# A change to a kernel

A Trainium2 kernel in raw Bass. Each change is traced through the code before it is run; then its result is given, and at the end why.

## The inputs

From the reference program:

~~~python
D_MODEL = 1024
BATCH = 1
SEQ = 256
DEPTH = 2
CTX_LEN = 256
GRID_W = 64
HEAD_DIM = 64
ROPE_BASE = 10000.0
EPS = 1e-6
CHUNK = 128
D_RET = D_MODEL // 2
D_MLSTM = D_MODEL // 2
H_RET = D_RET // HEAD_DIM
H_MLSTM = D_MLSTM // HEAD_DIM
CONV_W = 3
AB_IN = 4 * D_RET + 4 * D_MLSTM + 4 * H_MLSTM
AB_SPLITS = tuple(int(s) for s in np.cumsum([D_RET] * 4 + [D_MLSTM] * 4))
H_ATTN = D_MODEL // HEAD_DIM
H_KV = 4
GQA_G = H_ATTN // H_KV
WINDOW = 128
BLK = 128
ATTN_IN = D_MODEL + 2 * H_KV * HEAD_DIM
D_FF = ((8 * D_MODEL // 3 + 255) // 256) * 256
N_MIXERS = 2
N_LAYERS_A = (DEPTH + 1) // 2
N_LAYERS_B = DEPTH // 2
N_MOD = 6
MLA_HEADS = 16
Q_LORA = 512
KV_LORA = 256
QK_NOPE = 64
QK_ROPE = 32
V_HEAD = 64
ROPE_THETA = 10000.0
Q_BLOCK = 128
MASK_VALUE = -1e30
GDN_HEADS = 8
GDN_DK = 128
GDN_DV = 128
CONV_K = 4
CHUNK_2 = 64
D_FF_2 = 2816
N_EXPERTS = 8
TOP_K = 2
D_FF_EXPERT = 1408
MLA_IN = Q_LORA + KV_LORA + QK_ROPE
_drawn_inputs = setup_inputs
def setup_inputs(seed=0):
    out = dict(first_inputs(seed))
    for name, value in second_inputs(seed + 1).items():
        if name != "x":
            out[name + "_2"] = value
    return out
def setup_inputs(seed=0):
    import zlib
    import numpy as np
    out = dict(_drawn_inputs(seed))
    spreads = {}
    factors = {'norm_w': 3.653,
     'ret_norm_w': 6.27,
     'mlstm_conv_b': 8.0,
     'mlstm_norm_w': 8.0,
     'attn_q_norm_w': 8.0,
     'attn_k_norm_w': 8.0,
     'attn_sink': 8.0,
     'norm_mix_2': 2.932,
     'mla_q_norm_2': 7.936,
     'mla_kv_norm_2': 3.218,
     'gdn_out_norm_2': 10.787,
     'norm_ffn_2': 8.0}
    for name, (base, spread) in spreads.items():
        noise = np.random.default_rng([zlib.crc32(name.encode()), seed]).standard_normal(out[name].shape)
        drawn = base * np.exp(spread * noise) if base else spread * noise
        out[name] = __import__('jax').numpy.asarray(drawn.astype(out[name].dtype))
    for name, factor in factors.items():
        out[name] = (out[name] * factor).astype(out[name].dtype)
    return out
~~~

## The kernel

This version passes the check below. Parts that the changes do not touch are left out, as marked.

~~~python
import math
from contextlib import ExitStack, contextmanager
import concourse.bass as bass
from concourse import mybir
F32 = mybir.dt.float32
I32 = mybir.dt.int32
ALU = mybir.AluOpType
ACT = mybir.ActivationFunctionType
X = mybir.AxisListType.X
P = 128
D = 1024
KD = D // P
L = 256
T2 = 512
EPS = 1e-6
HD = 64
# ... lines 17 to 56 left out
class Count:
    def __init__(self):
        self.n, self.i, self.per = 0, None, 0
    def next(self):
        self.n += 1
        return self.n if self.i is None else self.i * self.per + self.n
    def ahead(self, k):
        return self.n - k if self.i is None else self.i * self.per + (self.n - k)
    def place(self, places):
        assert self.i is None or self.per % places == 0
        return (self.n - 1) % places
# ... lines 68 to 70 left out
        before = {}
# ... lines 72 to 78 left out
def build(nc, A, out, stop=99):
    ctx = ExitStack()
    with ctx:
# ... lines 82 to 101 left out
        xT = at(room(KD * T2), KD, T2)
        h0 = room(KD * T2)
        hT = at(h0, KD, T2)
# ... lines 105 to 114 left out
        rstd = at(room(T2), T2)
# ... lines 116 to 124 left out
        def const(name, rows=(0, P)):
            a, w = CONST[name]
            return at(const0 + a, w, rows=rows)
        ident = const("ident")
# ... lines 129 to 140 left out
        banks = ctx.enter_context(nc.psum_tensor("banks", [P, 8, 512], F32))
        PS = [banks[:, i, :] for i in range(8)]
# ... lines 143 to 150 left out
        def col(name, first=0, n=None):
            g, r, m = col_at[name]
            n = m - first if n is None else n
            return pack_cols[:, g, r + first:r + first + n]
        s = {}
        for name in (
            "const_loaded", "vectors_loaded", "x_loaded", "phase_loaded", "rows_loaded", "packs_turned", "packs_copied",
            "cond_ready", "x_turned", "x_copied", "panel_used", "ada_ready", "ada_taken", "gain_ready",
            "square_ready", "sum_ready", "mean_ready", "rstd_ready", "scaled", "h_ready",
# ... lines 160 to 162 left out
            "gates_split", "moved_ready", "moved_taken", "picks_ready", "most_ready", "acc_ready", "acc_step", "rows_ready", "out_stored",
            "strip_exped", "strip_made", "mix_rows_made", "mix_rows_stored", "floor_cleared", "floor_moved", "mix_cols_ready",
# ... lines 165 to 171 stand in the diff
            "g_scaled", "g_final_turned", "g_final",
            "tok_turned", "tok_copied", "sum_cleared",
# ... lines 174 to 185 left out
        xin = work(0, 4, D)
# ... lines 187 to 334 left out
        def _(sp):
            panels = Count()
            def load(k, n, halves):
                m = panels.next()
                place = panels.place(NSLOT)
                if panels.i is not None or panels.n > NSLOT:
                    sp.wait_ge(s["panel_used"], panels.ahead(NSLOT))
                dst = slot(place, k, n)
                for ks, ns, src in halves:
                    sp.dma_start(dst[:, ks, ns], src).then_inc(panel_loaded[place], 16)
# ... lines 345 to 370 left out
            for j, name in enumerate(("x", "ctx")):
                sp.dma_start(work(2 * j * D, 2, D), A[name].rearrange("a (t p) n -> p (a t) n", p=P)).then_inc(s["x_loaded"], 16)
# ... lines 373 to 375 left out
            if stop >= 1:
# ... lines 377 to 381 left out
                def spread_ctx(h):
                    sp.dma_start(mix_ctx[h], mix_rows[h:h + 1, 0:768].to_broadcast([P, 768])).then_inc(mix_loaded[h], 16)
                def spread_lat(h):
                    sp.dma_start(mix_lat[h][:, 0:768], mix_rows[h:h + 1, 768:1536].to_broadcast([P, 768])).then_inc(mix_loaded[8 + h], 16)
                    for d in range(2):
                        sp.dma_start(mix_lat[h][:, 768 + d * T2:768 + d * T2 + L],
                                     mix_rows[h:h + 1, 1536 + d * L:1792 + d * L].to_broadcast([P, L])).then_inc(mix_loaded[8 + h], 16)
# ... lines 389 to 423 left out
            if stop >= 8:
                gu = A["moe_w_gate_up_2"][0].rearrange("e (k p) n -> p (e k) n", p=P)
                dn = A["moe_w_down_2"][0].rearrange("e (k p) n -> p (e k) n", p=P)
                def load_expert(k, n, parts):
# ... lines 428 to 431 left out
                    for ks, src in parts:
                        sp.dma_start(dst[:, ks, :], src).then_inc(panel_loaded[place], 16)
                for e in range(NE):
                    for q in range(3):
                        w = T2 if q < 2 else 3 * P
                        for first in (0, FE):
                            load_expert(8, w, [(slice(k, k + 4), gu[:, e * KD + k:e * KD + k + 4, first + q * T2:first + q * T2 + w])
                                               for k in (0, 4)])
                    for q in range(2):
                        for parts in ((0, 3, 6), (6, 9, 11)):
                            load_expert(parts[2] - parts[0], T2,
                                        [(slice(a - parts[0], z - parts[0]), dn[:, e * KE + a:e * KE + z, q * T2:(q + 1) * T2])
                                         for a, z in zip(parts, parts[1:])])
            fin = work(0, 2, D)
            sp.wait_ge(s["final_copied"], 4)
            sp.dma_start(out.rearrange("a (t p) n -> p (a t) n", p=P), fin).then_inc(s["out_stored"], 16)
            sp.wait_ge(s["out_stored"], 16)
        @block.tensor
# ... lines 450 to 457 stand in the diff
                ins = nc.tensor.matmul(o, lhsT, rhs, start=start, stop=stop)
                if fresh[0]:
# ... lines 460 to 462 left out
            def turn(o, i):
                n = i.partition_size()
                return nc.tensor.transpose(o, i, ident[0:n, 0:n])
            def panel(k, n, beside=False):
                m = c["panels"]
# ... lines 468 to 470 left out
                if m.i is not None:
# ... lines 472 to 478 left out
            def await_(name, stream):
                pe.wait_ge(s[name], c[stream].next())
# ... lines 481 to 484 left out
            def ada(cond):
# ... lines 486 to 490 left out
                for j in range(2):
                    for k in range(8):
                        by = conds[:, cond + j, k:k + 1].to_broadcast([P, 32])
# ... lines 494 to 496 left out
            def ada_sum(nconds, acc=acc_t):
                m = c["panels"]
# ... lines 499 to 504 left out
                for j in range(nconds):
                    for a in range(4):
# ... lines 507 to 521 stand in the diff
                pending[:] = [parts]
            def block_ready(k):
                if pending:
                    pe.wait_ge(s["h_ready"], c["h"].n - pending[0] * (7 - k))
                    if k == 7:
                        pending.clear()
            def out_item():
                n = c["out"].next()
                if c["out"].i is not None or n > 2:
                    pe.wait_ge(s["out_taken"], c["out"].ahead(2))
                return PS[6 + c["out"].place(2)]
            def project_out(width, taken=None, steps=0, by="att_taken", src=hT):
                for n in range(2):
                    w = panel(8, 512)
                    for b in range(4):
                        bank = out_item()
                        for k in range(8):
                            if taken is not None and n == 0 and b == 0:
# ... lines 540 to 547 left out
            def project(w, lhs_cols, width, kb=8, src=None, rows=(0, P)):
                src = hT if src is None else src
# ... lines 550 to 555 left out
            def project_tok(w, tile, cols, width, kb=8, src=None):
                src = hT if src is None else src
# ... lines 558 to 652 left out
            for g, pack in enumerate(PACKS):
                n = sum(x for _, x in pack)
                last = turn(PS[6][:, g * P:g * P + n], pack_rows[0:n, g, :])
            last.then_inc(s["packs_turned"], 1)
            pe.wait_ge(s["x_loaded"], 32)
            for k in range(8):
                if k >= 4:
                    pe.wait_ge(s["x_copied"], k - 3)
                for t in range(4):
                    last = turn(PS[k % 4][:, t * P:(t + 1) * P], xin[:, t, k * P:(k + 1) * P])
# ... lines 663 to 666 left out
            pe.wait_ge(s["x_copied"], 8)
            if stop >= 1:
# ... lines 669 to 674 stand in the diff
                for n, kind in enumerate("fftfffft"):
                    w = panel(8, 512)
                    for b in range(4):
# ... lines 678 to 681 left out
                        if n == 2:
                            if b == 0:
                                pe.wait_ge(s["proj_taken"], 9)
                            for i in (b, 4 + b):
                                bank = proj_item()
                                nc.tensor.matmul(bank[:, 0:L], const("rot"), qk[:, i, 0:L], start=True, stop=True)\
# ... lines 688 to 721 left out
                def ret_sums(p):
                    pe.wait_ge(s["ret_squared"], p + 1)
                    nc.tensor.matmul(PS[6][0:12, :], const("half_sums")[:, 6 - 2 * p:18 - 2 * p], ret_sq[p % 2],
                                     start=False, stop=False, skip_group_check=True).then_inc(s["ret_summed"], 1)
# ... lines 726 to 745 left out
                pe.wait_ge(s["proj_taken"], c["proj"].n)
# ... lines 747 to 769 left out
                for k in range(8):
# ... lines 771 to 774 left out
                    for d in range(2):
                        for j in range(2):
                            g = 32 * (2 * j + d)
                            last = nc.tensor.matmul(bank[j * HD:(j + 1) * HD, d * L:(d + 1) * L],
                                                    ident[:, g + p:g + p + 1].to_broadcast([P, HD]),
                                                    inv_rows[:, half * L:(half + 1) * L], start=True, stop=True)
                    last.then_inc(s["y_spread"], 1)
                await_("rstd_ready", "root")
                for p in range(4):
                    head_rows(root_rows, 4 + 2 * p, p, proj_item())
                for p in range(4):
                    pe.wait_ge(s["y_squared"], p + 1)
                    last = nc.tensor.matmul(PS[4][0:12, :], const("half_sums")[:, 6 - 2 * p:18 - 2 * p], y_sq[:, p, :],
                                            start=False, stop=False, skip_group_check=True)
                last.then_inc(s["y_summed"], 1)
                await_("rstd_ready", "root")
                for p in range(4):
                    head_rows(root_rows, 4 + 2 * p, p, proj_item())
# ... lines 793 to 798 stand in the diff
                    if step < N:
                        if step >= 2:
# ... lines 801 to 813 left out
                            pe.wait_ge(s["att_taken"], first + n - 1)
                        weigh(n, PS[2 + n % 2]).then_inc(s["att_out"], 1)
# ... lines 816 to 821 stand in the diff
                    for b in range(4):
                        project(w, slice(b * P, (b + 1) * P), L)
                def square_sum(b):
# ... lines 825 to 830 left out
                    nc.tensor.matmul(o, const("halves"), i, start=True, stop=True).then_inc(s["proj_ready"], 1)
# ... lines 832 to 842 left out
                for b in range(10):
                    bank = proj_item()
                    i = a_q[:, b, :] if b < 8 else a_k2[:, b - 8, 0:L]
                    nc.tensor.matmul(bank[:, 0:L], const("rot"), i, start=True, stop=True).then_inc(s["proj_ready"], 1)
                await_("dve_for_pe", "dve")
                def score(n, bank):
                    for j in range(2):
                        r = slice(j * HD, (j + 1) * HD)
# ... lines 851 to 853 left out
                def turns_of(n, j, bank):
                    for t in range(4):
                        last = turn(bank[:, t * P:(t + 1) * P], a_prob[:, n % 3, j, t * P:(t + 1) * P])
                    return last
                def weigh(n, bank):
                    for t in range(4):
                        for j in range(2):
                            last = nc.tensor.matmul(bank[j * HD:(j + 1) * HD, 0:P], a_v[:, t, (n // 4) * HD:(n // 4 + 1) * HD],
                                                    a_turn[:, n % 2, j, t * P:(t + 1) * P], start=t == 0, stop=t == 3)
                    return last
                attention(16, 0, score, turns_of, weigh)
# ... lines 865 to 873 stand in the diff
                    project(w, slice(b * P, (b + 1) * P), L)
                w = panel(8, 288)
# ... lines 876 to 878 left out
                for first, blocks in ((0, 4), (4, 2)):
                    bank = proj_item()
                    for k in range(blocks):
                        await_("square_ready", "sq")
                        last = nc.tensor.matmul(bank[:, 0:L], const("ones"), a_sq[:, first + k, :], start=k == 0, stop=k == blocks - 1)
                    last.then_inc(s["proj_ready"], 1)
                bank = proj_item()
                pe.wait_ge(s["proj_taken"], c["proj"].n - 3)
                nc.tensor.matmul(bank[64:96, 0:L], const("rot32", (64, 96)), m_kr[64:96, :], start=True, stop=True)\
# ... lines 888 to 923 left out
                def turns_of_m(n, j, bank):
                    v = a_prob[:, n % 3, j, :]
                    turn(bank[:, 0:P], v[:, L:L + P])
                    turn(bank[:, P:L], v[:, 0:P])
                    return turn(bank[:, L:L + P], v[:, P:L])
                def weigh_m(n, bank):
                    for t, a, z in ((0, 0, L), (1, P, L)):
                        for j in range(2):
                            h = 2 * n + j
                            v = a_turn[:, n % 2, j, 0:L] if t == 0 else a_turn[:, n % 2, j, L:L + P]
                            last = nc.tensor.matmul(bank[j * HD:(j + 1) * HD, a:z], m_v[:, t, h * HD:(h + 1) * HD], v,
                                                    start=t == 0, stop=t == 1)
                    return last
                attention(8, 16, score_m, turns_of_m, weigh_m)
# ... lines 938 to 946 stand in the diff
                for j in range(2):
                    for k in range(8):
                        block_ready(k)
                        last = mm(bank[0:8, j * L:(j + 1) * L], w[:, k, 8 * j:8 * j + 8], hT[:, k, 0:L], k == 0, k == 7)
                last.then_inc(s["proj_ready"], 1)
                for n in range(6):
                    w = panel(8, 512)
                    for b in range(4):
                        project(w, slice(b * P, (b + 1) * P), L)
                        if (n, b) == (4, 3):
                            for q in range(2):
                                bank = proj_item()
                                for h in range(8):
# ... lines 960 to 963 left out
                                    last = nc.tensor.matmul(bank[0:8, 0:L], const("pick_row")[:, 7 - h:15 - h], g_sq[:, 8 * q + h, :],
# ... lines 965 to 979 left out
                for h in range(8):
# ... lines 981 to 984 left out
                    elif h in (4, 5):
                        pe.wait_ge(s["proj_taken"], c["proj"].n - 1)
# ... lines 987 to 1073 left out
                pe.wait_ge(s["proj_taken"], c["proj"].n)
# ... lines 1075 to 1110 left out
                            .then_inc(s["scan_ready"], 1)
                final_turn(4)
# ... lines 1113 to 1118 stand in the diff
                    for k in range(8):
                        block_ready(k)
                        last = mm(PS[7][:, t * NE:(t + 1) * NE], hT[:, k, t * P:(t + 1) * P], rw[:, k, :], k == 0, k == 7)
                last.then_inc(s["pe_for_dve"], 1)
                for n in range(4):
                    for b in range(4):
                        k = (n % 2) * 4 + b
                        last = turn(PS[n][:, b * P:(b + 1) * P], hT[:, k, (n // 2) * P:(n // 2 + 1) * P])
                    last.then_inc(s["tok_turned"], 1)
                await_("dve_for_pe", "dve")
                for t in range(2):
                    last = turn(PS[7][0:8, 128 + t * P:128 + (t + 1) * P], r_comb[:, t, :])
                last.then_inc(s["pe_for_dve"], 1)
                await_("dve_for_pe", "dve")
                for t in range(2):
                    turn(PS[7][:, 8 * t:8 * t + 8], r_row[:, 2, t * P:(t + 1) * P])
                turn(PS[7][0:1, 16:24], r_row[:, 1, L - 1:L]).then_inc(s["pe_for_dve"], 1)
# ... lines 1136 to 1184 left out
                def put_back(e, moved):
                    pe.wait_ge(s["moved_taken"], moved)
# ... lines 1187 to 1199 left out
                with pe.If(most <= CAP):
# ... lines 1201 to 1204 left out
                    for e in range(NE):
# ... lines 1206 to 1228 left out
                        for m in range(2):
                            bank = moved_item()
                            for first, end in ((0, 6), (6, KE)):
                                w = panel(end - first, T2)
                                if m == 0 and first == 0:
                                    pe.wait_ge(s["moved_taken"], c["moved"].n - (2 if e < NE - 1 else 1))
# ... lines 1235 to 1248 left out
                with pe.Else():
# ... lines 1250 to 1255 left out
                    for e in range(NE):
                        for q in range(6):
# ... lines 1258 to 1264 left out
                            for bank, w in ((PS[pl], both[0]), (PS[2 + pl], both[1])):
                                for b in range(nb):
                                    f = (2 * (q % 2) + b) * P
                                    for k in range(8):
                                        last = mm(bank[:, b * L:(b + 1) * L], w[:, k, f:f + P], hT[:, k, 0:L], k == 0, k == 7)
# ... lines 1270 to 1277 left out
                                    last = mm(bank[:, 0:L], of(k)[:, b * P:(b + 1) * P], e_act[:, k, :], k == 0, k == KE - 1)
                                last.then_inc(s["out_ready"], 1)
# ... lines 1280 to 1285 stand in the diff
                    n = 2 * t + half
                    for b in range(4):
                        last = turn(PS[n][:, b * P:(b + 1) * P], hT[:, half * 4 + b, t * P:(t + 1) * P])
                    last.then_inc(s["x_turned"], 1)
# ... lines 1290 to 1296 stand in the diff
                dve.wait_ge(s["dve_step"], c["step"].next())
            def await_(name, stream):
                dve.wait_ge(s[name], c[stream].next())
# ... lines 1300 to 1302 left out
            def scale(o, i, by, plus=None, op1=ALU.add):
                if plus is None:
                    return V.tensor_scalar(o, i, by, None, ALU.mult)
                return V.tensor_scalar(o, i, by, plus, ALU.mult, op1)
            def stt(o, a, sc, b, op0=ALU.mult, op1=ALU.add):
                return V.scalar_tensor_tensor(out=o, in0=a, scalar=sc, in1=b, op0=op0, op1=op1)
            def tt(o, a, b, op=ALU.mult):
                return V.tensor_tensor(o, a, b, op)
            def ada_steps(cond, nconds, acc, first, end):
                w = slot(c["panels"].place(NSLOT), 8, 512)
                for k in range(first, end):
                    if k:
                        dve.wait_ge(s["acc_step"], c["astep"].n)
# ... lines 1316 to 1326 left out
            def ada_acc(cond, nconds, acc=acc_t):
# ... lines 1328 to 1335 left out
                for k in range(8):
                    for j in range(nconds):
# ... lines 1338 to 1340 left out
                        else:
                            last = stt(acc[:, j, :], w[:, k, :], cc, acc[:, j, :])
                        if k < 7:
                            last.then_inc(s["acc_step"], 1)
                            c["astep"].next()
                    if k < 7:
                        dve.wait_ge(s["acc_step"], c["astep"].ahead(0))
                last.then_inc(s["acc_ready"], 1)
            def ada(bias, par, i, nconds=2):
# ... lines 1350 to 1353 left out
                link(tt(own, PS[4 + n.place(2)][:, 0:m * 32].rearrange("p (a r) -> p a r", a=m),
                        const("own_row").unsqueeze(1).to_broadcast([P, m, 32])))
                link(V.tensor_reduce(ada_cols[:, 0:m], own, X, ALU.add))
                cols = mod[:, par, bass.ds(i * 4, 4), 0:nconds] if not isinstance(i, int) else \
                    mod[:, par, i * 4:i * 4 + 4, 0:nconds]
# ... lines 1359 to 1371 stand in the diff
                if not final:
# ... lines 1373 to 1385 stand in the diff
                bank = PS[6 + n.place(2)]
                blk = lambda a, t: a[:, m, t] if isinstance(m, int) else a[:, bass.ds(m, 1), t].squeeze(1)
                for j in range(parts):
                    t = slice(j * L, (j + 1) * L)
                    if isinstance(m, int):
                        xv, gv = xT[:, m, t], mod[:, par, 24 * which + 16 + m, j:j + 1]
                    else:
                        xv = xT[:, bass.ds(m, 1), t]
                        gv = mod[:, par, bass.ds(m + (24 * which + 16), 1), j:j + 1]
                        xv, gv = xv.squeeze(1), gv.squeeze(1)
                    last = stt(xv, bank[:, t], gv, xv)
                last.then_inc(s["out_taken"], 1)
            def add_square(m, width, squares):
                c["nsq"].next()
                if 1 <= m < 7:
                    dve.wait_ge(s["norm_squared"], c["nsq"].n)
# ... lines 1402 to 1404 left out
                    else:
                        last.then_inc(s["norm_added"], 1)
# ... lines 1407 to 1412 left out
            def item(bank_only=False):
                await_("proj_ready", "proj")
                return PS[c["proj"].place(4)]
            def ffn(width, par, bias, cond, nconds, norm_of):
# ... lines 1417 to 1426 left out
                with turns(dve, 5, ada=(c["ada"], 2), gu=(c["gu"], 4 // nb), panels=(c["panels"], 4),
                           astep=(c["astep"], 14 * nconds), step=(c["step"], 4)) as i:
# ... lines 1429 to 1445 left out
            def ffn_blocks(blk, par, bias, cond, norm_of):
# ... lines 1447 to 1449 left out
                dve.wait_ge(s["h_ready"], c["scaled"].n)
# ... lines 1451 to 1515 left out
            for k in range(8):
                dve.wait_ge(s["x_turned"], k + 1)
                V.tensor_copy(xT[:, k, :], PS[k % 4][:, :]).then_inc(s["x_copied"], 1)
            dve.wait_ge(s["rows_loaded"], NROW * 16)
            V.tensor_scalar(lgam[:, 1, :], lgam[:, 0, :], 256.0, None, ALU.mult).then_inc(s["dve_for_act"], 1)
            V.tensor_scalar(lgam[:, 2, :], lgam[:, 0, :], -1.0, None, ALU.mult).then_inc(s["dve_for_act"], 1)
# ... lines 1522 to 1533 left out
            if stop >= 1:
# ... lines 1535 to 1555 left out
                def rotate(b):
                    bank = item()
                    rope(qk[:, b, 0:L], bank, rope_tmp).then_inc(s["proj_taken"], 1)
                    dve.wait_ge(s["proj_taken"], c["proj"].n)
# ... lines 1560 to 1582 left out
                for b in range(8):
# ... lines 1584 to 1595 left out
                    stt(y3[:, :, 0:L - 1], x3[:, :, 1:L], w(2), y3[:, :, 0:L - 1]).then_inc(s["proj_taken"], 1)
# ... lines 1597 to 1603 left out
                for t in range(4):
                    bank = item()
                    if t == 0:
                        dve.wait_ge(s["proj_taken"], c["proj"].n - 1)
# ... lines 1608 to 1639 left out
                V.reciprocal(inv_rows, floor).then_inc(s["den_ready"], 1)
# ... lines 1641 to 1653 left out
                def headed(b, name):
                    bank = item()
                    stt(mixed[:, b, :], bank[:, :], col(name, b % 4, 1), mixed[:, b, :], ALU.mult, ALU.mult).then_inc(s["proj_taken"], 1)
# ... lines 1657 to 1662 left out
                V.reciprocal(inv_rows[0:32, :], PS[4][0:32, :]).then_inc(s["mean_ready"], 1)
# ... lines 1664 to 1683 left out
            if stop >= 3:
# ... lines 1685 to 1689 left out
                def inverse(b0, b1):
                    V.reciprocal(a_sq[:, b0:b1, :], a_sq[:, b0:b1, :]).then_inc(s["mean_ready"], 1)
# ... lines 1692 to 1694 left out
                def q_normed(b0):
                    await_("rstd_ready", "rstd")
                    for b in range(b0, b0 + 4):
                        stt(a_q[:, b, :], a_q[:, b, :], col("attn_q_norm_w"), a_sq[:, b, :], ALU.mult, ALU.mult)
                for b in range(8):
                    bank = item()
                    scale(a_sq[:, b, :], bank[:, 0:L], 1.0 / HD, EPS).then_inc(s["proj_taken"], 1)
                dve.wait_ge(s["proj_taken"], c["proj"].n)
# ... lines 1703 to 1707 left out
                for b in range(2):
                    bank = item()
                    scale(sq2(b), bank[:, :], 1.0 / HD, EPS).then_inc(s["proj_taken"], 1)
                dve.wait_ge(s["proj_taken"], c["proj"].n)
# ... lines 1712 to 1716 left out
                for b in range(2):
                    await_("rstd_ready", "rstd")
                    last = stt(a_k2[:, b, :], a_k2[:, b, :], col("attn_k_norm_w"), sq2(b), ALU.mult, ALU.mult)
                last.then_inc(s["dve_for_pe"], 1)
                for b in range(10):
# ... lines 1722 to 1724 left out
                    dve.wait_ge(s["proj_taken"], c["proj"].n)
# ... lines 1726 to 1734 left out
                def most(n, bank):
                    pair, h, a = slice(2 * n, 2 * n + 2), n // 2 * 2, P - (n % 2) * P
# ... lines 1737 to 1741 left out
                def normed(n):
                    pair = slice(2 * n, 2 * n + 2)
# ... lines 1744 to 1753 left out
            if stop >= 5:
# ... lines 1755 to 1760 left out
                for j, n in ((0, Q_LORA), (1, KV_LORA)):
                    bank = item()
                    scale(a_rs[:, j, :], bank[:, 0:L], 1.0 / n, EPS).then_inc(s["proj_taken"], 1)
                dve.wait_ge(s["proj_taken"], c["proj"].n)
                V.reciprocal(a_rs[:, 0:2, :], a_rs[:, 0:2, :]).then_inc(s["mean_ready"], 1)
                await_("rstd_ready", "rstd")
# ... lines 1767 to 1796 left out
                dve.wait_ge(s["proj_taken"], c["proj"].n)
                V.tensor_copy(a_k[R, :, :], m_kr[R, :].unsqueeze(1).to_broadcast([32, 16, L]))
                def rotated(b):
# ... lines 1800 to 1803 left out
                    dve.wait_ge(s["proj_taken"], c["proj"].n - 1)
# ... lines 1805 to 1813 left out
                for h in range(16):
                    bank = item()
                    V.tensor_copy(a_k[0:HD, h, :], bank[0:HD, 0:L]).then_inc(s["proj_taken"], 1)
# ... lines 1817 to 1820 left out
                dve.wait_ge(s["proj_taken"], c["proj"].n)
# ... lines 1822 to 1843 left out
            if stop >= 7:
# ... lines 1845 to 1848 left out
                dve.wait_ge(s["proj_taken"], c["proj"].n)
# ... lines 1850 to 1855 left out
                    last = V.tensor_tensor_scan(g_cum[:, t * P:(t + 1) * P], const("ones", (0, 8)), g_raw[:, 1, t * P:(t + 1) * P],
                                                0.0, ALU.mult, ALU.add)
                link(last)
                by_t = lambda v: v.rearrange("p (t n) -> p t n", t=2)
                def norm_rows():
# ... lines 1861 to 1864 left out
                    dve.wait_ge(s["proj_taken"], c["proj"].n)
# ... lines 1866 to 1874 left out
                def tap(b):
# ... lines 1876 to 1881 left out
                    stt(acc[:, 3:L], bank[:, 0:L - 3], w(0), acc[:, 3:L]).then_inc(s["proj_taken"], 1)
# ... lines 1883 to 1954 left out
                def out_sums(g):
# ... lines 1956 to 1958 left out
                    V.reciprocal(rs, rs).then_inc(s["mean_ready"], 1)
                def out_scaled(g):
                    await_("rstd_ready", "rstd")
# ... lines 1962 to 1965 left out
                def out_turned(g):
                    for h in range(4 * g, 4 * g + 4):
                        dve.wait_ge(s["g_final_turned"], h + 1 if h >= 4 else (h | 1) + 1)
                        V.tensor_scalar(hT[:, h, 0:L], final_bank(h), col("gdn_out_norm_2"), None,
                                        ALU.mult).then_inc(s["g_final"], 1)
# ... lines 1971 to 1998 left out
            if stop >= 8:
# ... lines 2000 to 2021 left out
                tt(r_comb, s3, tot.unsqueeze(2).to_broadcast([P, 2, NE])).then_inc(s["dve_for_pe"], 1)
# ... lines 2023 to 2026 left out
                link(V.tensor_tensor_scan(count, const("ones", (0, 8))[:, 0:1].to_broadcast([8, L]), own, 0.0, ALU.mult, ALU.add))
# ... lines 2028 to 2051 left out
                with dve.If(most <= CAP):
# ... lines 2053 to 2063 left out
                    for m in range(8):
# ... lines 2065 to 2068 left out
                        stt(xv, moe_sum(m), mod[:, 1, 40 + m, 0:1], xv).then_inc(s["out_taken"], 1 if m else 8 * NE - 7)
                for n, x in c.items():
                    x.n, x.i, x.per = at_start[n]
                with dve.Else():
# ... lines 2073 to 2077 left out
                    with turns(dve, NE // 2, gu=(c["gu"], 12), out=(c["out"], 16), astep=(c["astep"], 12)) as i:
                        for j in range(2):
                            e = i * 2 + j
                            for q in range(6):
# ... lines 2082 to 2086 left out
                                tt(sv, sv, e_row[:, bass.ds(e, 1), :].to_broadcast([P, nb, L])).then_inc(s["acc_step"], 1)
                                dve.wait_ge(s["acc_step"], c["astep"].next())
# ... lines 2089 to 2093 left out
            dve.wait_ge(s["scaled"], c["scaled"].n)
            dve.nop().then_inc(s["dve_for_pe"], 1)
            for n in range(4):
                dve.wait_ge(s["x_turned"], 8 + n + 1)
# ... lines 2098 to 2104 stand in the diff
            def link(ins):
                ins.then_inc(s["act_step"], 1)
                act.wait_ge(s["act_step"], c["step"].next())
            def squares(width, dst):
                for k in range(KD):
# ... lines 2110 to 2112 left out
                        act.wait_ge(s["x_copied"], k + 1)
                    ac(dst[:, k, 0:width], xT[:, k, 0:width], ACT.Square).then_inc(s["norm_squared"], 1)
# ... lines 2115 to 2123 stand in the diff
                        v = hT[:, k, j * L:(j + 1) * L]
                        ac(v, v, ACT.Identity, bias=mod[:, par, 24 * which + k, j:j + 1]).then_inc(s["h_ready"], 1)
# ... lines 2126 to 2160 left out
            for g, r, src in vector_rows():
# ... lines 2162 to 2164 left out
                if src.shape[1] != P:
                    act.dma_start(pack_rows[r:r + 1, g, HD:P], src).then_inc(s["vectors_loaded"], 16)
            act.dma_start(at(phase0, NPHASE_A), A["phase_a"]).then_inc(s["phase_loaded"], 16)
            with nc.allow_non_contiguous_dma(reason="a few small vectors"):
                act.dma_start(lgam[:, 0, :], A["ret_log_gamma"].rearrange("a d h -> a (d h)").to_broadcast([P, 16])).then_inc(s["rows_loaded"], 16)
                act.dma_start(rowvec[:, 16:32], A["attn_sink"].to_broadcast([P, 16])).then_inc(s["rows_loaded"], 16)
# ... lines 2171 to 2177 left out
            if stop >= 1:
# ... lines 2179 to 2277 left out
                ac(root_rows[0:32, :], inv_rows[0:32, :], ACT.Sqrt).then_inc(s["rstd_ready"], 1)
# ... lines 2279 to 2282 left out
                await_("mean_ready", "mean")
                ac(root_rows[0:32, :], inv_rows[0:32, :], ACT.Sqrt).then_inc(s["rstd_ready"], 1)
# ... lines 2285 to 2334 left out
            if stop >= 5:
                norm(0, 0, 1)
                act.dma_start(pos[64:96, :].bitcast(I32), A["positions_2"].to_broadcast([32, L])).then_inc(s["rows_loaded"], 16)
# ... lines 2338 to 2341 left out
                await_("dve_for_act", "fa")
# ... lines 2343 to 2351 left out
            if stop >= 7:
                norm(1, 0, 1)
                act.dma_start(at(phase0, NPHASE_G), A["phase_g"]).then_inc(s["phase_loaded"], 16)
                await_("dve_for_act", "fa")
# ... lines 2356 to 2365 left out
                def spread_rows():
                    act.wait_ge(s["g_stored"], 16)
                    for h in range(8):
                        act.dma_start(g_pair[:, h, :, :, :].rearrange("p t a n -> p (t a n)"),
                                      decay_rows[h:h + 1, :].to_broadcast([P, T2])).then_inc(s["g_spread"], 16)
# ... lines 2371 to 2444 left out
            if stop >= 8:
                norm(1, 1, 1)
                await_("dve_for_act", "fa")
# ... lines 2448 to 2454 left out
                def moved(o, width):
                    await_("moved_ready", "moved")
                    ac(o, PS[2 + c["moved"].place(2)][:, 0:width], ACT.Copy).then_inc(s["moved_taken"], 1)
                def taken_bank():
                    await_("moved_ready", "moved")
# ... lines 2460 to 2463 left out
                def acts_turned(q):
# ... lines 2465 to 2472 left out
                    ac(o[:, 0:nb, HD:CAP], bank[:, L:L + 32 * nb].rearrange("p (b n) -> p b n", b=nb), ACT.Copy).then_inc(s["moved_taken"], 1)
                def silu(width):
# ... lines 2475 to 2478 left out
                with act.If(most <= CAP):
                    gathered(0)
                    moved(back[:, 0, :, :].rearrange("p a n -> p (a n)"), T2)
                    for e in range(NE):
# ... lines 2483 to 2490 left out
                        if e < NE - 1:
                            moved(back[:, 1 - e % 2, :, :].rearrange("p a n -> p (a n)"), T2)
# ... lines 2493 to 2497 left out
                with act.Else():
                    with turns(act, NE // 2, gu=(c["gu"], 12)):
                        for _ in range(2):
                            for q in range(6):
# ... lines 2502 to 2504 left out
                                pl = c["gu"].place(2)
# ... lines 2506 to 2512 stand in the diff
            def link(ins):
                ins.then_inc(s["pool_step"], 1)
                pool.wait_ge(s["pool_step"], step.next())
            if stop >= 1:
                pool.wait_ge(s["scaled"], 2 * KD)
                nc.gpsimd.memset(floor, 200.0).then_inc(s["floor_cleared"], 1)
                for h in range(8):
                    pool.wait_ge(s["strip_exped"], h + 1)
                    same, cross = strip(h, 0), strip(h, 1)
                    link(nc.gpsimd.tensor_tensor(same, same, strip_tmp[h % 2][0], ALU.mult))
                    nc.gpsimd.tensor_tensor(same[:, P:2 * P], same[:, P:2 * P], ident, ALU.add)
                    nc.gpsimd.tensor_tensor(cross, cross, strip_tmp[h % 2][1], ALU.add).then_inc(s["strip_made"], 1)
                for i in range(16):
                    pool.wait_ge(mix_loaded[i], 16 if i < 8 else 48)
                    e = mix_ctx[i] if i < 8 else mix_lat[i - 8]
                    for a, mask in ((0, "upto"), (4 * P, "from")):
                        v = e[:, a:a + L].rearrange("p (a t) -> p a t", a=2)
                        last = nc.gpsimd.tensor_tensor(v, v, const(mask).unsqueeze(1).to_broadcast([P, 2, P]), ALU.add)
# ... lines 2531 to 2537 stand in the diff
                    sums, summed = blk_s[i % 2], blk.sums(i)
# ... lines 2539 to 2547 left out
            for stage, scaled in enumerate((2 * KD, 6 * KD, 8 * KD)):
                if stage in FFN_BLOCKS:
                    sum_blocks(Blocks(stage), scaled)
            if stop >= 7:
# ... lines 2552 to 2556 left out
                for h in range(8):
                    v = g_pair[:, h, :, :, :].rearrange("p t a n -> p t (a n)")
                    nc.gpsimd.tensor_tensor(v, v, g_hide.unsqueeze(1).to_broadcast([P, 2, L]), ALU.add).then_inc(s["g_masked"], 1)
# ... lines 2560 to 2562 left out
                for g in range(2):
                    pool.wait_ge(s["g_compact"], g + 1)
                    m = slice(8 * g, 8 * g + 8)
                    for lev in range(1, 5):
                        nc.gpsimd.tensor_tensor(g_am[:, lev - 1, m, :], g_ac[:, m, :], g_mask[lev].unsqueeze(1).to_broadcast([P, 8, 32]),
                                                ALU.mult).then_inc(s["g_level_masked"], 1)
# ... lines 2569 to 2579 left out
def host_constants():
# ... lines 2581 to 2598 left out
    inv = (np.float32(10000.0) ** (-np.arange(n, dtype=np.float32) / np.float32(n))).astype(np.float32)
# ... lines 2600 to 2651 left out
~~~

## The check

Each version is built for the chip and then run in the instruction-level simulator with its race detector on. The run must end, and the outputs must be finite and agree with the reference within bounds. A version can fail by a data race, a semaphore race, a deadlock, NaN or inf, wrong values, a read of memory that it has not written, or a refusal by the build. The simulator fills memory that was never written with NaN and refuses most reads of bytes that still belong to an earlier tile. The race detector takes semaphore waits and drains, with what follows from them, as order. Queue order serves between TensorE's matmuls and transposes, except in the row-tile case below; on another engine it does not order a compute instruction's write after an earlier compute instruction's read, whatever the distance. It also counts as data races, when nothing orders them, two engines on one PSUM bank and 32-partition quadrant, reads included; two matmuls from different row tiles of one tiling mode into one bank and quadrant; and two Pool instructions in which different Q7 cores both read or both write the same 16 partitions, the cores being counted from each operand's start partition. A wait on an engine's compute instruction covers its earlier compute instructions. Most reads of SBUF or PSUM bytes last written under another tensor's name are refused, padding included.

## Change 1, to the kernel above

~~~diff
--- before.py
+++ after.py
@@ -165,7 +165,7 @@
             "mix_masked", "mix_exped", "unit_scored", "unit_weighed", "unit_valued", "num_taken", "ret_squared", "ret_summed",
             "den_ready", "y_spread", "y_scaled", "y_ready", "y_squared", "y_gated", "y_summed",
             "att_scored", "att_maxed", "att_exped", "att_normed", "att_turned", "att_copied", "att_out", "att_taken",
-            "norm_squared", "norm_added",
+            "norm_squared", "norm_added", "norm_meaned", "norm_rooted", "norm_spread",
             "g_rows_ready", "g_stored", "g_spread", "g_masked", "g_decayed", "g_cols_turned", "g_cols_ready", "g_end_ready", "g_summed", "g_logs", "g_grown", "g_keyed",
             "g_paired", "g_compact", "g_level_masked", "g_turned", "g_u", "g_u_copied", "g_w", "g_diag", "g_half", "g_inverted",
             "g_tok_turned", "g_tok_copied", "scan_ready", "scan_u0", "scan_s", "scan_r", "scan_u1", "scan_out", "scan_squared",
@@ -450,8 +450,7 @@
         def _(pe):
             c = {n: Count() for n in ("panels", "ada", "gu", "out", "proj", "sq", "h", "sum", "dve", "act", "pool",
                                       "score", "exp", "turn", "o", "ret", "inv", "acc", "moved", "picks", "nsq", "nadd")}
-            c["root"] = Count()
-            c["root"].n = 1
+            c["root"], c["rooted"] = Count(), Count()
             fresh, held = [0], [0]
             last_panel = [0]
             def mm(o, lhsT, rhs, start=True, stop=True):
@@ -507,15 +506,23 @@
                         last = mm(quarter(bank, j, a), const("ones")[:, 0:32], columns(acc[:, j, :], a))
                 last.then_inc(s["ada_ready"], 1)
             def norm_sum(width, src=hT, added=True):
-                m = c["nsq"]
+                m, tiles = c["nsq"], width // P
                 if added:
                     await_("norm_added", "nadd")
+                nc.tensor.matmul(PS[3][:, 0:tiles], const("ones", (HD, P)), const("ident", (HD, P))[:, 0:tiles], start=True, stop=True)
                 for k in (0, 7) if added else range(KD):
                     if k or not added:
                         pe.wait_ge(s["norm_squared"], m.n + k + 1)
-                    last = nc.tensor.matmul(PS[3][:, 0:width], const("ones"), src[:, k, 0:width], start=k == 0, stop=k == KD - 1)
+                    for i in range(tiles):
+                        last = nc.tensor.matmul(PS[3][:, i:i + 1], src[:, k, i * P:(i + 1) * P], const("ones")[:, 0:1],
+                                                start=False, stop=k == KD - 1, skip_group_check=True)
                 last.then_inc(s["sum_ready"], 1)
                 m.n += KD
+            def norm_spread(width):
+                await_("norm_rooted", "rooted")
+                for i in range(width // P):
+                    nc.tensor.matmul(PS[6][:, i * P:(i + 1) * P], rstd[:, i:i + 1].to_broadcast([P, P]), ident,
+                                     start=True, stop=True).then_inc(s["norm_spread"], 1)
             pending = []
             def await_h(parts):
                 c["h"].n += 8 * parts
@@ -669,6 +676,7 @@
                 norm_sum(T2, added=False)
                 for _ in range(2):
                     ada(0)
+                norm_spread(T2)
                 await_h(2)
                 w = panel(8, 32)
                 project(w, slice(0, 32), T2, rows=(0, 32))
@@ -793,6 +801,7 @@
                 project_out(T2, c["proj"].n - 8, 1, "proj_taken", mixed)
             if stop >= 2:
                 norm_sum(T2, squares_t)
+                norm_spread(T2)
                 ffn(T2, 2, Blocks(0))
             def attention(N, first, score, turns_of, weigh):
                 for step in range(N + 3):
@@ -816,6 +825,7 @@
             TC, OT = [0], [16]
             if stop >= 3:
                 norm_sum(T2)
+                norm_spread(T2)
                 await_h(2)
                 for _ in range(2):
                     w = panel(8, 512)
@@ -865,9 +875,11 @@
                 project_out(L, 0, 2)
             if stop >= 4:
                 norm_sum(L, squares_t)
+                norm_spread(L)
                 ffn(L, 1)
             if stop >= 5:
                 norm_sum(L)
+                norm_spread(L)
                 await_h(1)
                 w = panel(8, 512)
                 for b in range(4):
@@ -938,9 +950,11 @@
                 project_out(L, 16, 1)
             if stop >= 6:
                 norm_sum(L, squares_t)
+                norm_spread(L)
                 ffn(L, 1)
             if stop >= 7:
                 norm_sum(L)
+                norm_spread(L)
                 await_h(1)
                 w = panel(8, 16)
                 bank = proj_item()
@@ -1113,6 +1127,7 @@
                 project_out(L, 0, 1, "g_final")
             if stop >= 8:
                 norm_sum(L, squares_t)
+                norm_spread(L)
                 await_h(1)
                 fresh[0], held[0] = held[0], 0
                 for t in range(2):
@@ -1280,6 +1295,7 @@
                         fresh[0], held[0] = held[0], 0
                         mm(PS[5][0:1, 0:8], const("ones")[:, 0:1], const("ones")[:, 0:8])
             norm_sum(L, added=False)
+            norm_spread(L)
             await_("dve_for_pe", "dve")
             for t in range(2):
                 for half in range(2):
@@ -1290,7 +1306,7 @@
         @block.vector
         def _(dve):
             c = {n: Count() for n in ("ada", "gu", "out", "proj", "sum", "rstd", "scaled", "dve", "act", "pe", "score", "exp",
-                                      "turn", "o", "fa", "inv", "step", "st", "ot", "silu", "masked", "pair", "panels", "astep", "nsq")}
+                                      "turn", "o", "fa", "inv", "step", "st", "ot", "silu", "masked", "pair", "panels", "astep", "nsq", "spread")}
             V = nc.vector
             def link(ins):
                 ins.then_inc(s["dve_step"], 1)
@@ -1359,13 +1375,11 @@
                 bc = bias[:, bass.ds(i * 4, 4)] if not isinstance(i, int) else bias[:, i * 4:i * 4 + 4]
                 tt(cols, ada_cols[:, 0:m].rearrange("p (j b) -> p b j", j=nconds),
                    bc.unsqueeze(2).to_broadcast([P, 4, nconds]), ALU.add).then_inc(s["ada_taken"], 1)
-            def mean(bank, width, n, where=None, add=EPS):
-                where = rstd if where is None else where
-                link(scale(where[:, 0:width], bank[:, 0:width], 1.0 / n, add))
-                V.reciprocal(where[:, 0:width], where[:, 0:width]).then_inc(s["mean_ready"], 1)
             def norm(par, which, weight, parts, final=False, between=()):
                 await_("sum_ready", "sum")
-                mean(PS[3], parts * L, D)
+                tiles = 2 * parts
+                link(scale(rstd[:, 0:tiles], PS[3][:, 0:tiles], 1.0 / D, EPS))
+                V.reciprocal(rstd[:, 0:tiles], rstd[:, 0:tiles]).then_inc(s["norm_meaned"], 1)
                 for i in between:
                     ada(col("ada_b", 0, 48), 0, i)
                 dve.wait_ge(s["ada_taken"], c["ada"].n)
@@ -1373,13 +1387,16 @@
                     nw = weight.unsqueeze(2).to_broadcast([P, KD, parts])
                     link(stt(gain[:, :, 0:parts], mod[:, par, 24 * which + 8:24 * which + 16, 0:parts], 1.0, nw,
                              ALU.add, ALU.mult))
-                await_("rstd_ready", "rstd")
+                dve.wait_ge(s["norm_spread"], c["spread"].n + 2)
                 for k in range(KD):
                     for j in range(parts):
+                        if k == 0 and j:
+                            dve.wait_ge(s["norm_spread"], c["spread"].n + tiles)
                         t = slice(j * L, (j + 1) * L)
                         g = weight[:, k:k + 1] if final else gain[:, k, j:j + 1]
-                        stt(hT[:, k, t], xT[:, k, t], g, rstd[:, t], ALU.mult, ALU.mult).then_inc(s["scaled"], 1)
+                        stt(hT[:, k, t], xT[:, k, t], g, PS[6][:, t], ALU.mult, ALU.mult).then_inc(s["scaled"], 1)
                         c["scaled"].next()
+                c["spread"].n += tiles
             def add_out(par, which, parts, m):
                 n = c["out"]
                 await_("out_ready", "out")
@@ -2098,7 +2115,7 @@
                 V.tensor_copy(work(0, 2, D)[:, n // 2, (n % 2) * 512:(n % 2 + 1) * 512], PS[n][:, :]).then_inc(s["final_copied"], 1)
         @block.scalar
         def _(act):
-            c = {n: Count() for n in ("gu", "out", "proj", "mean", "scaled", "h", "fa", "exp", "max", "turn", "o", "tr", "pair", "step", "moved")}
+            c = {n: Count() for n in ("gu", "out", "proj", "mean", "scaled", "h", "fa", "exp", "max", "turn", "o", "tr", "pair", "step", "moved", "norms")}
             ac = lambda o, i, f, **k: nc.scalar.activation(o, i, f, **k)
             def await_(name, stream):
                 act.wait_ge(s[name], c[stream].next())
@@ -2115,9 +2132,12 @@
             def root(v, width=None):
                 await_("mean_ready", "mean")
                 ac(v, v, ACT.Sqrt).then_inc(s["rstd_ready"], 1)
+            def norm_root(tiles):
+                await_("norm_meaned", "norms")
+                ac(rstd[:, 0:tiles], rstd[:, 0:tiles], ACT.Sqrt).then_inc(s["norm_rooted"], 1)
             def norm(par, which, parts):
                 squares(parts * L, squares_t if which else hT)
-                root(rstd[:, 0:parts * L])
+                norm_root(2 * parts)
                 for k in range(KD):
                     for j in range(parts):
                         await_("scaled", "scaled")
@@ -2506,7 +2526,7 @@
                                 ac(e_silu[:, pl, 0:nb * L], PS[pl][:, 0:nb * L], ACT.Silu).then_inc(s["silu_ready"], 1)
                 c["out"].n += 64
             squares(L, hT)
-            root(rstd[:, 0:L])
+            norm_root(2)
         @block.gpsimd
         def _(pool):
             step = Count()
@@ -2531,7 +2551,7 @@
                     last.then_inc(s["mix_masked"], 1)
             def sum_blocks(blk, scaled):
                 G = nc.gpsimd
-                pool.wait_ge(s["scaled"], scaled + 1)
+                pool.wait_ge(s["h_ready"], scaled + blk.width // 32)
                 for i in range(1, 11):
                     m = blk.first + 2 * i
                     w = slot(m % NSLOT, 8, 512)
~~~

### Trace

**Step 1, the hunks.**
- The semaphore list gains `norm_meaned`, `norm_rooted` and `norm_spread`.
- TensorE counters: `root` starts at 0 instead of 1, and `rooted` is new.
- `norm_sum` now writes `PS[3][:, 0:tiles]`: a seed matmul, then one-column matmuls with the activations as stationary operand. `norm_spread` is new: it writes `PS[6]` from `rstd[:, i:i+1]` broadcast against `ident`.
- A `norm_spread` call follows each of the nine `norm_sum` calls: three with T2 (stages 1, 2, 3), the rest with L.
- VectorE: counter `spread` is added, `mean` is removed, and `norm` works on `rstd[:, 0:tiles]` and scales from `PS[6]`.
- ScalarE: counter `norms` and `norm_root` are added, and `norm` and the final norm use them.
- Pool: `sum_blocks` waits on `h_ready` instead of `scaled`.

**Step 2, the seed matmul.** Does it leave zeros with the bits set? `const("ident", (HD, P))[:, 0:tiles]` is rows 64 to 127, columns 0 to 3 of the identity. Its diagonal starts at column 64 there, so the operand is zero, and ones times zero is 0. It has `start=True`, so by the Trainium skill's PSUM page it clears the bits of bank 3 in all four quadrants and then sets those of columns 0 to 3. Later matmuls with `start=False` therefore add onto 0. Column 1 starting after column 0 clears nothing. Both operands start on partition 64. The seed uses a 64-row tile and its successors the full array, so they are not two row tiles of one tiling mode. The arithmetic closes.

**Step 3, the sums.** Each matmul computes `src[:, k, tile].T @ ones[:, 0:1]`: 128 tokens land on 128 partitions, and tile i goes in column i. For T2, tiles = 4; for L, 2. With `added`, k takes 0 and 7 as before. `sum_ready` rides on the last matmul, which covers the earlier ones. The shapes agree with VectorE's `PS[3][:, 0:tiles]`, where `tiles = 2 * parts`.

**Step 4, is the seed early on bank 3?** In the `added=False` case it precedes the `norm_squared` wait. At the first norm, `pe.wait_ge(s["x_copied"], 8)` stands before it, so VectorE's copies out of `PS[3]` are done. At the end of the kernel, bank 3 was last used by the expert code. `put_back` waits on `moved_taken` there, but the calls and the dense branch's waits are partly left out, so that place cannot be fully closed from the printed lines.

**Step 5, the semaphore chain.** VectorE scales into `rstd`, `link` waits, and the reciprocal increments `norm_meaned` once. ScalarE's `norm_root` awaits it, takes the root in place and increments `norm_rooted`. TensorE awaits that with `c["rooted"]`. Each is one increment per norm and one count per norm. The next norm overwrites `rstd` after `sum_ready`, which follows the spread matmuls on TensorE. In the first stage TensorE runs `ada(0)` twice before `norm_spread(T2)`, and VectorE takes its `between` items before its wait on `norm_spread`, so no cycle appears. `root` now starts at 0 because `rstd_ready` no longer counts a norm before the first await in stage 1. This agrees with the new producers.

**Step 6, spread values.** The matmul takes `rstd[:, i:i+1].to_broadcast([P, P])` as stationary operand and `ident` as moving operand. Output column t on every partition is `rstd[t, i]`, that is, the value of token i·128 + t. The values are right. The old contents of `PS[6]` are read by VectorE or ScalarE ahead of the increments that TensorE awaits in `norm_rooted`, on the printed uses.

**Step 7, spread against scaling, parts = 2.** TensorE issues, with start and stop set:
- i = 0: `PS[6][:, 0:128]`, `norm_spread` becomes 1;
- i = 1: columns 128 to 255, becomes 2;
- i = 2: columns 256 to 383, becomes 3;
- i = 3: columns 384 to 511, becomes 4.

VectorE runs `dve.wait_ge(s["norm_spread"], c["spread"].n + 2)`, which with `c["spread"].n` = 0 passes at 2. For k = 0, j = 0 it then issues the `stt` with `PS[6][:, 0:256]` as input. Only at k = 0, j = 1 does `dve.wait_ge(s["norm_spread"], c["spread"].n + tiles)` demand 4.

Does anything order that first `stt` against matmuls 2 and 3? The wait at 2 covers matmuls 0 and 1 only. TensorE waits for nothing from VectorE inside the loop of `norm_spread`, so matmuls 2 and 3 may run while VectorE reads. Their columns are disjoint, yet all 512 fp32 columns fill one 2 KiB bank, and all four operations span partitions 0 to 127. The Trainium skill's PSUM page says that a TensorE write and a VectorE access to the same bank and quadrant collide even at disjoint columns, and that the hardware raises an error instead of arbitrating. The check counts the same pair as a data race. Nothing closes this suspicion.

**Step 8, where it occurs.** The first T2 norm is in stage 1. The same wait recurs with bases 4 and 8 in stages 2 and 3. For L, tiles = 2, so the first wait already covers both matmuls and no such pair exists.

**Step 9, after the spread.** TensorE next writes bank 6 in the stage's later matmuls, for example those of `out_item`. TensorE reaches those through `h_ready`, which ScalarE raises after `scaled`, and `block_ready` at k = 7 requires them all, so VectorE's scaling reads are over. VectorE's `stt` has one PSUM tensor input, which is legal.

**Step 10, the Pool wait.** `scaled + blk.width // 32`: stage 0 gives 16 + 16 = 32, the full second norm. For L, 256 // 32 = 8, so 48 + 8 = 56 and 64 + 8 = 72. These equal the cumulative `h_ready` totals, one per k and j. Reachable, on the printed increments.

**Step 11, weighing.** The removed `mean` might have callers in lines left out; the printed statistics call `scale` and `reciprocal` directly, so no refusal shows. The bank 6 pair is unordered on every schedule and appears in the first norm, ahead of the partly unseen bank 3 seed at the end. The forecast is a data race: the VectorE read of `PS[6][:, 0:256]` beside TensorE writes to `PS[6][:, 256:512]`.

Verdict before the run: it fails with a data race (chance of passing: 4 in 100).

### Result

The version failed with a data race.

~~~text
PsumBankConflict: PSUM bank conflict (core 0): DVE READ(banks) and the earlier PE WRITE(banks) both use PSUM bank 6, partitions 0-31, and nothing orders them: the earlier instruction is PE instruction #329 and engine DVE is only synchronized with PE instructions through #327.
Prior Instruction I-1131 :  PE Matmult out=[dt.float32@banks_set+3456:[[4096, 128], [1, 128]]] in=[dt.float32@mem_set+24576:[[53200, 128], [1, 128]], dt.float32@mem_set+29127:[[53200, 128], [0, 128]]] start_tensor_calc=True stop_tensor_calc=True tile_size=(128, 128) tile_position=(0, 0)  update:S[norm_spread]++1
Current Instruction I-12736 : DVE TensorScalarPtr wait:S[norm_spread]>=2 out=[dt.float32@mem_set+20480:[[53200, 128], [1, 256]]] in=[dt.float32@mem_set+16384:[[53200, 128], [1, 256]], dt.float32@mem_set+28644:[[53200, 128], [1, 1]], dt.float32@banks_set+3072:[[4096, 128], [1, 256]]] op0=AluOpType.mult reverse0=False op1=AluOpType.mult reverse1=False apply_transpose=False is_tensor_scalar_addr=False is_scalar_tensor_tensor=True is_tensor_tensor_scan=False negate_second_output=False  update:S[scaled]++1
~~~

## Trying a fix

Step 7 found this fault. PE #329 writes `banks_set+3456`, its matmul i = 3; DVE reads from 3072 after `norm_spread>=2`, which covers only #327. A repair can count all `tiles` before the first read, in step 8's places too, through the shared `norm`.

~~~diff
--- before.py
+++ after.py
@@ -1388,9 +1388,7 @@
                     link(stt(gain[:, :, 0:parts], mod[:, par, 24 * which + 8:24 * which + 16, 0:parts], 1.0, nw,
                              ALU.add, ALU.mult))
-                dve.wait_ge(s["norm_spread"], c["spread"].n + 2)
+                dve.wait_ge(s["norm_spread"], c["spread"].n + tiles)
                 for k in range(KD):
                     for j in range(parts):
-                        if k == 0 and j:
-                            dve.wait_ge(s["norm_spread"], c["spread"].n + tiles)
                         t = slice(j * L, (j + 1) * L)
                         g = weight[:, k:k + 1] if final else gain[:, k, j:j + 1]
~~~

The first wait now covers every spread matmul, so each scaling read of bank 6 follows all its writes. The threshold is reachable: TensorE issues `tiles` increments without waiting for the scaling, and bases stay 0, 4, 8 and onward. No cycle is added. The remaining risk is a fault this race hid, chiefly the early seed on bank 3 in the final `norm_sum`, or left-out uses of bank 6. Passing is more likely than not. Chance of passing: 80 in 100.

The patched version passed the check.

The pass confirms the cause. The patch cures the fault: with four increments counted, all spread writes to bank 6 precede the first scaling read. For L the threshold stays 2. It gives up the overlap of the first `stt` with the last two spread matmuls at T2; `PS[6]` as source and the one-column sums stay. The patched version was not run on a chip. No other printed place needs mending.

## Why change 1 failed

Bank and quadrant decide, not address: the Trainium skill's PSUM page states this, and the check applies the same rule. Before the change VectorE scaled from `rstd` in SBUF, and its read of the norm's sums, in `PS[3]`, came after `sum_ready`, which rides on the last matmul.

A chip could meet this fault: the page measured a TensorE write against a VectorE read as `PSUM_COLLISION` with wrong data, also at disjoint columns. That needs the two to overlap in time; for this kernel it is not run.

The trace in hindsight. The forecast of the trace was right, and step 7, which holds, decided it. Recounted: three T2 calls of nine, spread bases 0, 4 and 8 there, and `scaled + blk.width // 32` gives 32, 56 and 72.

Step 4's doubt about the bank 3 seed rested on left-out lines, as did step 11's about other callers of `mean`. Step 5's claim on `rstd_ready` and step 6's on old contents of `PS[6]` also lean on lines not all printed; step 10 leans on the unprinted `blk.width`. The build and the patched version, which keeps those parts, settle these as far as the check sees; on a chip they are not run.

To carry over. When a reader starts on part of a PSUM result after a partial semaphore count, check which bank and quadrant the producer's remaining matmuls write; disjoint columns of one bank and quadrant do not separate TensorE from VectorE.
